# A change to a kernel

A Trainium2 kernel in raw Bass. Each change is traced through the code before it is run; then its result is given, and at the end why.

## The inputs

From the reference program:

~~~python
D_MODEL = 2048
BATCH = 1
SEQ = 256
DEPTH = 1
A_HEADS = 8
A_KV_HEADS = 2
A_HEAD_DIM = 128
IDX_HEADS = 16
IDX_DIM = 64
TOPK_MAX = 256
M_HEADS = 8
M_Q_LORA = 512
M_KV_LORA = 256
M_NOPE = 128
M_ROPE = 64
M_V = 128
D_FF = 5632
CONV_W = 3
ROPE_THETA = 500000.0
ROT_FRACTION = 4
EPS = 1e-6
Q_BLOCK = 128
N_ADA = 6
IN_SIZES = (A_HEADS * A_HEAD_DIM, A_KV_HEADS * A_HEAD_DIM, A_KV_HEADS * A_HEAD_DIM,
            IDX_HEADS * IDX_DIM, IDX_DIM, IDX_HEADS,
            M_Q_LORA, M_KV_LORA, M_ROPE,
            D_MODEL, D_MODEL)
IN_DIM = sum(IN_SIZES)
IDX_W_SCALE = (IDX_HEADS * IDX_DIM) ** -0.5
N_MIXERS = 3
GRID_W = 64
BRANCH_W = D_MODEL
NORM_EPS = 1e-6
POOL_WINDOWS = (2, 4, 8, 16)
N_POOL_GROUPS = 4
POOL_GROUP_DIM = BRANCH_W // N_POOL_GROUPS
GLA_HEADS = 4
GLA_KEY_W = D_MODEL // 2
GLA_VAL_W = BRANCH_W
GLA_DK = GLA_KEY_W // GLA_HEADS
GLA_DV = GLA_VAL_W // GLA_HEADS
GLA_LOWRANK = 16
GLA_TAU = 16.0
GLA_CHUNK = 64
ATTN_HEAD_DIM = 128
ATTN_KV_HEADS = 4
def setup_inputs(seed=0):
    out = dict(first_inputs(seed))
    for name, value in second_inputs(seed + 1).items():
        if name != "x":
            out[name + "_2"] = value
    return out
def setup_inputs(seed=0):
    import zlib
    import numpy as np
    out = dict(_drawn_inputs(seed))
    spreads = {}
    factors = {'g_attn': 8.0,
     'g_ffn': 8.0,
     'b_ada': 5.739,
     'g_qa': 8.0,
     'g_ka': 8.0,
     'g_mq_lat': 8.0,
     'g_mkv_lat': 8.0,
     'g_qm': 8.0,
     'g_km': 8.0,
     'b_conv': 33.552,
     'b_mod_2': 19.59,
     'pool_scale_2': 25.824}
    for name, (base, spread) in spreads.items():
        noise = np.random.default_rng([zlib.crc32(name.encode()), seed]).standard_normal(out[name].shape)
        drawn = base * np.exp(spread * noise) if base else spread * noise
        out[name] = jnp.asarray(drawn.astype(out[name].dtype))
    for name, factor in factors.items():
        out[name] = (out[name] * factor).astype(out[name].dtype)
    return out
~~~

## The kernel

This version passes the check below. Parts that the changes do not touch are left out, as marked.

~~~python
from contextlib import ExitStack
import numpy as np
import concourse.bass as bass
from concourse import mybir
F32 = mybir.dt.float32
F32R = mybir.dt.float32r
I32 = mybir.dt.int32
ALU = mybir.AluOpType
ACT = mybir.ActivationFunctionType
AX = mybir.AxisListType.X
P = 128
D = 2048
S = 256
TOK = S // P
NC = 512
RAW, RING = 8, 4
# ... lines 17 to 34 left out
C_QA, C_KA, C_QI, C_KI, C_MQ, C_MKV, C_GATE = 0, 1024, 1536, 2560, 2640, 3152, 3472
PHASES = {}
_t = _c = 0
for _name, _n, _k in (("in", 7, 8), ("mq", 4, 2), ("mkv", 4, 1), ("gate", 8, 8), ("proj", 8, 4), ("wo", 4, 8),
                      ("up0", 8, 8), ("down0", 4, 8), ("up1", 8, 8), ("down1", 4, 8), ("up2", 6, 8), ("down2", 4, 6),
                      ("pin", 4, 8), ("gp0", 1, 8), ("grp0", 1, 2), ("gp1", 1, 8), ("grp1", 1, 2), ("gp2", 1, 8),
                      ("grp2", 1, 2), ("gp3", 1, 8), ("grp3", 1, 2), ("pout", 4, 8)):
    PHASES[_name] = (_t, _c, _n, _k)
# ... lines 43 to 48 stand in the diff
SH_A, SC_A, SH_F, GT_A, SC_F, GT_F, SH_2, SC_2, GT_2 = range(9)
COLS = [SH_A, SC_A, SH_F, GT_A, SC_F, SH_2, SC_2]
ROWS = [GT_F, GT_2]
REGION_SRC = [(0, 0), (0, 1), (0, 3), (0, 2), (0, 4), (0, 5), (1, 0), (1, 1), (1, 2)]
PAIRS = (4, 4, 3)
# ... lines 54 to 60 stand in the diff
    def link(self, ins):
        self.n += 1
        ins.then_inc(self.sem, 1)
        self.eng.wait_ge(self.sem, self.base + self.n)
# ... lines 65 to 70 left out
def build(nc, A, out):
    ctx = ExitStack()
    with ctx:
        def sb(name, shape, dt=F32, stack=ctx):
            return stack.enter_context(nc.sbuf_tensor(name, shape, dt))
        def sem(name):
            return ctx.enter_context(nc.semaphore(name))
        raw = sb("raw", [P, RAW, 2, NC])
        whi = sb("whi", [P, RING, 2, NC], F32R)
        wlo = sb("wlo", [P, RING, 2, NC], F32R)
        sa_hi = sb("sa_hi", [P, 16, S], F32R)
        sa_lo = sb("sa_lo", [P, 16, S], F32R)
        ada_ring = sb("ada_ring", [P, 2, D])
        ada_acc = sb("ada_acc", [P, D])
        vecs = sb("vecs", [P, NVEC])
        cvec = sb("cvec", [P, 4, 88])
        ident = sb("ident", [P, P])
        ones = sb("ones", [P, P])
        diag = sb("diag", [P, TOK, P])
        cact = sb("cact", [P, 2, 16])
        mod_s = sb("mod_s", [P, 16])
        mod_b = sb("mod_b", [P, 16])
# ... lines 93 to 97 left out
        with ExitStack() as st:
            xs = sb("xs", [P, TOK, D], stack=st)
            start_ring = sb("start_ring", [P, 4, D], stack=st)
            vstage = sb("vstage", [P, 6, P], stack=st)
# ... lines 102 to 107 stand in the diff
            pm = sb("pm", [P, TOK, 400], stack=st)
            p2 = sb("p2", [P, 3072], stack=st)
            mkv = sb("mkv", [P, 2 * H, 256], stack=st)
            gains = sb("gains", [P, 640], stack=st)
            posf = sb("posf", [P, 2, TOK], stack=st)
            tabs = sb("tabs", [P, 2, TOK, 56], stack=st)
# ... lines 114 to 152 left out
        acc = [[ctx.enter_context(nc.psum_tensor(f"acc{a}{b}", [P, NC], F32)) for b in range(TOK)] for a in range(2)]
        M = [ctx.enter_context(nc.psum_tensor(f"misc{a}", [P, NC], F32)) for a in range(4)]
        gates_dram = nc.dram_tensor("gates_dram", (8, P, TOK, NC), F32, kind="Internal").ap()
        raw_landed = [sem(f"raw_landed{i}") for i in range(RAW)]
        hi_ready, lo_ready, tile_used, chunk_evac = sem("hi_ready"), sem("lo_ready"), sem("tile_used"), sem("chunk_evac")
        ada_landed = [sem(f"ada_landed{i}") for i in range(2)]
        start_landed = [sem(f"start_landed{i}") for i in range(4)]
        ada_used, cols_summed, rows_summed, mod_ready, gt_ready = (sem(n) for n in (
            "ada_used", "cols_summed", "rows_summed", "mod_ready", "gt_ready"))
        consts_landed, vec_landed, x_landed, ones_ready = sem("consts_landed"), sem("vec_landed"), sem("x_landed"), sem("ones_ready")
        vec_turned, vec_ready, c_ready = sem("vec_turned"), sem("vec_ready"), sem("c_ready")
        ssq_cleared, xsq_done, ms_ready, sqrt_ready, diag_ready = (sem(n) for n in (
            "ssq_cleared", "xsq_done", "ms_ready", "sqrt_ready", "diag_ready"))
        nrm_turned, nrm_evac, nrm_hi, nrm_lo = sem("nrm_turned"), sem("nrm_evac"), sem("nrm_hi"), sem("nrm_lo")
# ... lines 167 to 186 left out
        W = {n: A[n][0].rearrange("(k p) n -> p k n", p=P) for n in
             ("w_in", "w_mq_up", "w_mkv_up", "w_pa", "w_pb", "w_o", "w_up", "w_down", "pool_w_in_2", "pool_w_out_2")}
        w_grp = A["pool_w_grp_2"][0].rearrange("g (k p) n -> p g k n", p=P)
        ada_src = [A["w_ada"][0].rearrange("(p t) n -> p t n", t=16), A["w_mod_2"][0].rearrange("(p t) n -> p t n", t=16)]
# ... lines 191 to 197 left out
        qiT = mkv
        merged = cv[:, 0:4, :].rearrange("p a n -> p (a n)").rearrange("p (t n) -> p t n", t=TOK)
# ... lines 200 to 205 stand in the diff
        @block.sync
        def _(sp):
            def tile_in(tb, off, src):
# ... lines 209 to 218 stand in the diff
                sp.dma_start(vstage[v:v + n, 0, :],
                             A[name][0, lo:lo + n * P].rearrange("(a b) -> a b", b=P)).then_inc(vec_landed, 16)
            for v, name, n in ((0, "pool_scale_2", 16), (16, "g_mq_lat", 4), (20, "g_mkv_lat", 2)):
                sp.dma_start(vstage[v:v + n, 1, :], A[name][0].rearrange("(a b) -> a b", b=P)).then_inc(vec_landed, 16)
            for j in range(3):
# ... lines 224 to 247 stand in the diff
                    tile_in(t, 0, W["w_mq_up"][:, 2 * k:2 * k + 2, lo:lo + NC])
                    t += 1
            for c in range(4):
                tile_in(t, 0, W["w_mkv_up"][:, 0:2, c * NC:(c + 1) * NC])
                t += 1
            def cut(w, j, c, base=0, first=0):
                return w[:, first + 2 * j:first + 2 * j + 2, bass.ds(c * NC + base, NC)]
            def stream(name, w, base=0, first=0):
                t0, _, n, k = PHASES[name]
# ... lines 257 to 289 left out
            for h in range(2):
                sp.wait_ge(outD, h + 1)
                sp.dma_start(outv[:, 0, h * D // 2:(h + 1) * D // 2], X[:, 0, h * D // 2:(h + 1) * D // 2]).then_inc(storedS, 16)
            sp.wait_ge(storedS, 32)
        @block.gpsimd
        def _(pool):
            nc.gpsimd.memset(ones[:, :], 1.0).then_inc(ones_ready, 1)
            def ada_in(n, off=0):
                src, reg = REGION_SRC[n // 16]
                if n >= 34:
# ... lines 300 to 305 stand in the diff
            pool.dma_start(causal[:, :, :], A["causal"]).then_inc(att_landed, 16)
            col = 0
# ... lines 308 to 324 left out
            pool.dma_start(gt[:, :], A["b_ada"][:, 2 * D:3 * D].broadcast_to([P, D])).then_inc(bias_landed, 16)
            pool.dma_start(X[:, :, :], xv).then_inc(res_landed, 16)
            _, c0, _, _ = PHASES["proj"]
# ... lines 328 to 337 left out
            pool.dma_start(gt[:, :], A["b_ada"][:, 5 * D:6 * D].broadcast_to([P, D])).then_inc(bias_landed, 16)
# ... lines 339 to 345 left out
            pool.dma_start(gt[:, :], A["b_mod_2"][:, 2 * D:3 * D].broadcast_to([P, D])).then_inc(bias_landed, 16)
            pool.wait_ge(p_turned, 8)
            pool.dma_start(fgain, A["final_norm_g_2"].rearrange("(a n) -> a n", a=1).broadcast_to([P, D])).then_inc(fg_landed, 16)
        @block.scalar
        def _(act):
# ... lines 351 to 357 stand in the diff
            norms = [0]
            def sqrt_of_norm():
# ... lines 360 to 362 left out
            pairs = [0]
            def norm_hi(tmpv, hi, k0, npair):
                for b in range(npair):
                    act.wait_ge(nrm_evac, pairs[0] + 1)
                    nc.scalar.copy(hi[:, k0 + 2 * b:k0 + 2 * b + 2, :].rearrange("p a n -> p (a n)"),
                                   tmpv[:, pairs[0] % 2, :]).then_inc(nrm_hi, 1)
                    pairs[0] += 1
            def chunk_of(name, c, i=0, per=1):
                t0, c0, _, k = PHASES[name]
                act.wait_ge(tile_used, i * (per * k) + (t0 + (c + 1) * k))
                return acc[(c0 + c) % 2]
            act.wait_ge(consts_landed, 32)
            nc.scalar.activation(cact[:, :, :], craw[:, :, :], ACT.Silu).then_inc(c_ready, 1)
            act.wait_ge(x_landed, 16)
            act.wait_ge(ssq_cleared, 1)
            for t in range(TOK):
                if t:
# ... lines 380 to 396 stand in the diff
                        dst, ps = pm[:, t, :], pair[t][:, 112:512]
                    elif c < 3:
                        dst, ps = qi[:, t, 8 * (c - 1):8 * c, :], ps.rearrange("p (h d) -> p h d", d=ID)
                    elif c == 3:
                        dst = mql[:, t, :]
                    elif c == 4:
                        dst = pkv[:, t, :]
                    else:
                        dst = pq[:, :, :].rearrange("p (h t) d -> p t h d", t=TOK)[:, t, 4 * (c - 5):4 * (c - 4), :]
                        ps = ps.rearrange("p (h d) -> p h d", d=HD)
                    last = nc.scalar.copy(dst, ps)
                last.then_inc(chunk_evac, 1)
# ... lines 409 to 422 stand in the diff
            for b in range(4):
                act.wait_ge(qi_turned, b + 1)
                nc.scalar.copy(qiT[:, 2 * b:2 * b + 2, :].rearrange("p a n -> p (a n)"), M[b][:, :]).then_inc(qi_evac, 1)
            ahead(33)
# ... lines 427 to 468 left out
            for c in range(4):
# ... lines 470 to 473 left out
                pair = chunk_of("mq", c)
# ... lines 475 to 485 left out
            for c in range(4):
                ahead(t0 + c + 1 + RING)
                pair = chunk_of("mkv", c)
# ... lines 489 to 503 left out
            def gates_out(c, i):
                _, c0, _, _ = PHASES["gate"]
                pair = chunk_of("gate", c, i, 2)
# ... lines 507 to 612 left out
            def up_pair(part, i, shift, first):
# ... lines 614 to 627 left out
                pair = chunk_of(f"up{part}", 2 * shift, i, 2)
# ... lines 629 to 640 left out
                pair = chunk_of(f"up{part}", 2 * shift + 1, i, 2)
# ... lines 642 to 644 left out
            for part, n in enumerate(PAIRS):
# ... lines 646 to 648 left out
                t0, _, _, k = PHASES[f"down{part}"]
# ... lines 650 to 667 left out
            for c in range(4):
# ... lines 669 to 674 left out
                pair = chunk_of("pin", c)
# ... lines 676 to 678 left out
            act.wait_ge(ada_used, 144)
# ... lines 680 to 682 left out
            for n in range(4):
# ... lines 684 to 692 left out
                pair = chunk_of(f"gp{n}", 0)
# ... lines 694 to 709 left out
            act.wait_ge(diag_ready, 5)
            for h in range(2):
                half = slice(h * D // 2, (h + 1) * D // 2)
                nc.scalar.activation(X[:, 1, half], X[:, 1, half], ACT.Copy, scale=rstd[:, 1:2]).then_inc(outA, 1)
# ... lines 714 to 719 left out
        def _(dve):
# ... lines 721 to 723 left out
            def split(tb, off=0):
                if tb >= TILES:
                    return
                dve.wait_ge(hi_ready, tb + 1 + off)
# ... lines 728 to 747 stand in the diff
                dve.wait_ge(cols_summed, summed(r)[1])
                V.tensor_tensor(mod_b[:, :], M[0][:, 0:16], vecs[:, v:v + 16], ALU.add).then_inc(mod_ready, 1)
            def scale_ready(r, v, gain=None):
                dve.wait_ge(cols_summed, summed(r)[1])
                last = V.scalar_tensor_tensor(out=mod_s[:, :], in0=M[0][:, 0:16], scalar=1.0, in1=vecs[:, v:v + 16],
                                              op0=ALU.add, op1=ALU.add)
                if gain is not None:
                    link(last)
                    last = V.tensor_tensor(mod_s[:, :], mod_s[:, :], vecs[:, gain:gain + 16], ALU.mult)
                last.then_inc(mod_ready, 1)
            def gate_ready(r, half, b):
                k = ROWS.index(r)
                dve.wait_ge(bias_landed, 16 * (k + 2))
                dve.wait_ge(rows_summed, 2 * k + half + 1)
                for n in range(2):
                    cols = slice((2 * half + n) * NC, (2 * half + n + 1) * NC)
# ... lines 764 to 770 left out
            def norm_x(squares):
                dve.wait_ge(xsq_done, squares)
                link(V.reduce_sum(rstd[:, 0:TOK], ssq[:, :, :], AX))
                V.tensor_scalar(stat[:, 0, 0:TOK], rstd[:, 0:TOK], 1.0 / D, EPS, ALU.mult, ALU.add).then_inc(ms_ready, 1)
                norms[0] += 1
                dve.wait_ge(sqrt_ready, norms[0])
# ... lines 777 to 783 stand in the diff
                                    hi[:, k0 + 2 * b:k0 + 2 * b + 2, :].rearrange("p a n -> p (a n)").bitcast(F32),
                                    ALU.subtract).then_inc(nrm_lo, 1)
                p0 = pairs[0]
                for b in range(npair):
                    p = p0 + b
                    dve.wait_ge(nrm_turned, p + 1)
                    if b >= 2:
                        dve.wait_ge(nrm_lo, p - 1)
# ... lines 792 to 801 stand in the diff
                        low(b - 1, p - 1)
# ... lines 803 to 836 stand in the diff
                    done[0] += 1
                for _ in range(adas):
                    ada(ada_next[0])
                    ada_next[0] += 1
            ada_next = [16 * SH_F]
            def rope(v, tab, half, tmpv, axis, shape, done=None):
# ... lines 843 to 847 left out
                V.tensor_tensor(b, v2, si, ALU.mult)
                V.tensor_tensor(c, v2, co, ALU.mult)
                link(V.tensor_tensor(d, v1, si, ALU.mult))
                V.tensor_tensor(v1, a, b, ALU.subtract)
                last = V.tensor_tensor(v2, c, d, ALU.add)
                if done is None:
# ... lines 854 to 860 stand in the diff
                last = V.tensor_scalar(tabs[:, 0, t, :], tabs[:, 1, 0, :], posf[:, 1, t:t + 1], None, ALU.mult)
            link(last)
            link(V.tensor_copy(tabs[:, 1, :, :], tabs[:, 0, :, :]))
            kv = tmp[:, 0:224].rearrange("p (a t n) -> p a t n", a=2, t=TOK)
            for a, turn in ((0, 0.25), (1, 0.0)):
                link(V.tensor_scalar(kv[:, a], tabs[:, a, :, :], 1.0 / TWO_PI, turn, ALU.mult, ALU.add))
            link(V.tensor_scalar(kv, kv, ROUND, None, ALU.add))
            link(V.tensor_scalar(kv, kv, ROUND, None, ALU.subtract))
            flat = tabs[:, :, :, :].rearrange("p a t n -> p (a t n)")
            for part in (PI_HI, PI_MID, PI_LO):
# ... lines 871 to 878 stand in the diff
            dve.wait_ge(tab_ready, 1)
            rope(qi, 16, 8, tmp, 2, (TOK, IH))
# ... lines 881 to 883 left out
            V.tensor_copy(kirep[:, :, ID:2 * ID], ki).then_inc(qi_roped, 1)
# ... lines 885 to 890 stand in the diff
            V.tensor_scalar(stat[:, 0, TOK:2 * TOK], rstd[:, TOK:2 * TOK], 1.0 / KVLORA, EPS, ALU.mult, ALU.add).then_inc(ms_ready, 1)
# ... lines 892 to 894 left out
            diagonals(diag, 0)
            diagonals(diag2, TOK).then_inc(diag_ready, 1)
# ... lines 897 to 920 left out
            V.tensor_scalar(hstat[:, 0, 0:4], hstat[:, 0, 0:4], 1.0 / HD, EPS, ALU.mult, ALU.add).then_inc(hs_ms, 1)
            dve.wait_ge(hs_sqrt, 1)
            link(V.reciprocal(hstat[:, 1, 0:4], hstat[:, 1, 0:4]))
            for t in range(TOK):
                for g in range(GROUPS):
                    k = pkv[:, t, g * HD:(g + 1) * HD]
                    last = V.scalar_tensor_tensor(out=k, in0=k, scalar=hstat[:, 1, 2 * t + g:2 * t + g + 1], in1=gains[:, HD:2 * HD],
                                                  op0=ALU.mult, op1=ALU.mult)
# ... lines 929 to 931 left out
            kr = pm[:, :, KVLORA:KVLORA + MROT]
# ... lines 933 to 942 stand in the diff
            ada_begin(GT_A)
            dve.wait_ge(hs_ready, 1)
            km = hstat[:, 0, 36:52].rearrange("p (h t) -> p h t", t=TOK)
            link(V.tensor_tensor(km, km, hstat[:, 0, 52:54].unsqueeze(1).broadcast_to([P, H, TOK]), ALU.add))
            V.tensor_scalar(hstat[:, 0, 4:20], hstat[:, 0, 4:20], 1.0 / HD, EPS, ALU.mult, ALU.add)
            V.tensor_scalar(hstat[:, 0, 20:52], hstat[:, 0, 20:52], 1.0 / MD, EPS, ALU.mult, ALU.add).then_inc(hs_ms, 1)
# ... lines 949 to 1029 left out
            for b in range(2):
                at = slice(4 * b, 4 * b + 4)
                link(V.tensor_copy(sa_hi[:, at, :], oTA[:, at, :]))
                V.tensor_tensor(sa_lo[:, at, :], oTA[:, at, :], sa_hi[:, at, :].bitcast(F32), ALU.subtract).then_inc(o_lo, 1)
# ... lines 1034 to 1037 left out
            dve.wait_ge(cols_summed, summed(GT_A)[1])
            V.tensor_copy(gate_a[:, :], M[0][:, 0:16]).then_inc(mod_ready, 1)
            ada_begin(SC_F)
            dve.wait_ge(o_lo, 4)
            def half(n, side, i=0):
                t0, c0, _, _ = PHASES["proj"]
                dve.wait_ge(tile_used, i * 8 + (t0 + 8 * n + 4 * side + 4))
# ... lines 1045 to 1049 left out
                if side:
                    dve.wait_ge(chunk_evac, i * 2 + (c0 + 2 * n + 2))
                    V.tensor_tensor(merged, merged, gv2, ALU.add).then_inc(m_ready, 1)
                    dve.wait_ge(m_ready, i + (n + 1))
            def merged_lo(n):
                for q in range(2):
                    dve.wait_ge(m_hi, n * 2 + (q + 1))
                    V.tensor_tensor(sb_lo[:, bass.ds(n * 4 + 2 * q, 2), :], bank2(M[q]),
                                    sb_hi[:, bass.ds(n * 4 + 2 * q, 2), :].bitcast(F32), ALU.subtract).then_inc(m_lo, 1)
# ... lines 1059 to 1078 left out
            def gate_a_ready(half):
                dve.wait_ge(bias_landed, 16)
                dve.wait_ge(gate_spread, half + 1)
                for n in range(2):
                    cols = slice((2 * half + n) * NC, (2 * half + n + 1) * NC)
# ... lines 1084 to 1086 left out
            def update(name, c, i=0):
                t0, c0, _, k = PHASES[name]
                dve.wait_ge(tile_used, i * (2 * k) + (t0 + (c + 1) * k))
                cols = bass.ds(i * 2 * NC + c * NC, NC)
# ... lines 1091 to 1094 left out
                V.tensor_tensor(X[:, :, cols], X[:, :, cols], gv2, ALU.add).then_inc(x_updated, 1)
                dve.wait_ge(x_updated, i * 2 + (UPDATES[name] + c + 1))
            t0 = PHASES["wo"][0]
            n = 16 * SC_F + 8
            for c in range(4):
# ... lines 1100 to 1106 stand in the diff
                        n += 1
                    split(t0 + 8 * c + j + RING)
# ... lines 1109 to 1131 left out
            def times(pg):
                dve.wait_ge(cv_done, pg * 2 + 2)
                dve.wait_ge(silu_done, pg + 1)
                V.tensor_tensor(gv[:, :, :], cv[:, 0:4, :], cv[:, 4:8, :], ALU.mult).then_inc(gv_ready, 1)
# ... lines 1136 to 1166 left out
            for part, n in enumerate(PAIRS):
                first = (16 * GT_F, 16 * SH_2 + 8, 16 * GT_2)[part]
# ... lines 1169 to 1181 left out
                t0, _, _, k = PHASES[f"down{part}"]
# ... lines 1183 to 1231 left out
            for n in range(4):
                t0, c0, _, _ = PHASES[f"gp{n}"]
# ... lines 1234 to 1250 left out
            def final_gain(c):
                dve.wait_ge(xsq_done, TOK + 9 + c + 1)
                cols = slice(c * NC, (c + 1) * NC)
# ... lines 1254 to 1269 left out
            V.tensor_scalar(stat[:, 0, 0:TOK], rstd[:, 0:TOK], 1.0 / D, EPS, ALU.mult, ALU.add).then_inc(ms_ready, 1)
            final_gain(3)
            dve.wait_ge(sqrt_ready, norms[0] + 1)
            V.reciprocal(rstd[:, 0:TOK], stat[:, 1, 0:TOK]).then_inc(diag_ready, 1)
            dve.wait_ge(diag_ready, 5)
            for h in range(2):
                half = slice(h * D // 2, (h + 1) * D // 2)
                V.tensor_scalar(X[:, 0, half], X[:, 0, half], rstd[:, 0:1], None, ALU.mult).then_inc(outD, 1)
        @block.tensor
        def _(pe):
            mm = nc.tensor.matmul
            def tile(tb, off, hi, lo, ks, pair, first, last):
                pe.wait_ge(lo_ready, tb + 1 + off)
                for n, k in enumerate(ks):
                    for t in range(TOK):
                        xh, xl = hi[:, k, t * P:(t + 1) * P], lo[:, k, t * P:(t + 1) * P]
                        wh, wl = whi[:, tb % RING, n, :], wlo[:, tb % RING, n, :]
                        mm(pair[t][:, :], xh, wh, start=first and n == 0, stop=False)
                        mm(pair[t][:, :], xh, wl, start=False, stop=False)
                        end = mm(pair[t][:, :], xl, wh, start=False, stop=last and n == 1)
                end.then_inc(tile_used, 1)
            def bank_free(c, i=0, per=1):
                if c >= 2:
                    pe.wait_ge(chunk_evac, i * per + (c - 1))
            def tiles(name, c, js, hi, lo, i=0, per=1, k0=0, wait=None):
                t0, c0, _, k = PHASES[name]
                for j in js:
                    if j == 0:
                        bank_free(c0 + c, i, per)
                    if wait:
                        wait(j)
                    tile(t0 + c * k + j, i * (per * k), hi, lo, (k0 + 2 * j, k0 + 2 * j + 1), acc[(c0 + c) % 2], j == 0, j == k - 1)
            def sum_cols(r):
                pe.wait_ge(ada_used, 16 * (r + 1))
                for b in range(16):
                    last = mm(M[0][:, b:b + 1], ada_acc[:, b * P:(b + 1) * P], ones[:, 0:1], start=True, stop=True)
                last.then_inc(cols_summed, 1)
            def sum_rows(r, half, bank):
                pe.wait_ge(ada_used, 16 * (r + 1))
                for n in range(2):
                    last = mm(M[bank + n][:, :], ones[:, :], ada_acc[:, (2 * half + n) * NC:(2 * half + n + 1) * NC], start=True, stop=True)
                last.then_inc(rows_summed, 1)
            pairs = [0]
            diags = [0]
            def norm_turn(src, npair, scales=lambda k: diag):
                diags[0] += 1
                pe.wait_ge(diag_ready, diags[0])
                for b in range(npair):
                    if b >= 4:
                        pe.wait_ge(nrm_evac, pairs[0] + b - 3)
                    for kk in range(2):
                        for t in range(TOK):
                            k = 2 * b + kk
                            last = mm(M[b % 4][:, kk * S + t * P:kk * S + (t + 1) * P], src(t, k), scales(k)[:, t, :], start=True, stop=True)
                    last.then_inc(nrm_turned, 1)
                pairs[0] += npair
            pe.wait_ge(ones_ready, 1)
            pe.wait_ge(vec_landed, 16 * 13)
            nc.tensor.transpose(M[1][:, 0:P], vstage[:, 0, :], ident[:, :])
            nc.tensor.transpose(M[1][:, P:P + 22], vstage[0:22, 1, :], ident[0:22, 0:22]).then_inc(vec_turned, 1)
# ... lines 1330 to 1352 stand in the diff
                for t in range(TOK):
                    last = nc.tensor.transpose(M[b // 2][:, (b % 2) * S + t * P:(b % 2) * S + (t + 1) * P],
# ... lines 1355 to 1357 left out
            upto(29)
# ... lines 1359 to 1366 left out
            for b in range(4):
                upto(42 + 2 * b)
                if b == 0:
                    pe.wait_ge(nrm_lo, 11)
# ... lines 1371 to 1382 left out
                    last = nc.tensor.transpose(M[0][:, g * S + t * P:g * S + (t + 1) * P], pkv[:, t, g * HD:(g + 1) * HD], ident[:, :])
            last.then_inc(k_turned, 1)
# ... lines 1385 to 1391 stand in the diff
                nc.tensor.transpose(bank[:, P:2 * P], pr[:, s, 1, 0:P], ident[:, :])
                nc.tensor.transpose(bank[:, 2 * P:3 * P], pr[:, s, 1, P:2 * P], ident[:, :]).then_inc(done, 1)
            def weigh(pT, s, v, bank, evac, h, done):
                pe.wait_ge(evac, h + 1)
                mm(bank[:, 0:S], v[0], pT[:, s, 0:S], start=True, stop=False, skip_group_check=True)
                mm(bank[:, P:S], v[1], pT[:, s, S:384], start=False, stop=True, skip_group_check=True).then_inc(done, 1)
# ... lines 1398 to 1431 left out
            def turn_B(s, h):
                pe.wait_ge(B_staged, h + 1)
                for x, v in enumerate((qsB, ksB)):
                    for t in range(TOK):
                        at = slice(x * S + t * P, x * S + (t + 1) * P)
# ... lines 1437 to 1475 left out
            def proj(n, i, first):
                ready = [lambda j, s=s: pe.wait_ge(o_lo, 2 * s + j // 2 + 1) for s in range(2)] if first else [None, None]
                tiles("proj", 2 * n, (0, 1, 2), sa_hi, sa_lo, i, 2, wait=ready[0])
                if not first:
                    merged_turn(i)
                tiles("proj", 2 * n, (3,), sa_hi, sa_lo, i, 2, wait=ready[0])
# ... lines 1482 to 1488 stand in the diff
            def spread_gate(half):
# ... lines 1490 to 1501 left out
            tiles("wo", 0, (6, 7), sb_hi, sb_lo)
            spread_gate(1)
            for c in (1, 2):
                tiles("wo", c, range(8), sb_hi, sb_lo)
            tiles("wo", 3, (0, 1), sb_hi, sb_lo)
# ... lines 1507 to 1513 stand in the diff
                    for b in range(2):
# ... lines 1515 to 1519 left out
            def up_pair(part, i, shift, first, wait=None):
# ... lines 1521 to 1523 left out
                tiles(name, c, range(4), sa_hi, sa_lo, i, 2, wait=wait)
# ... lines 1525 to 1527 left out
                tiles(name, c, range(4, 8), sa_hi, sa_lo, i, 2, wait=wait)
# ... lines 1529 to 1531 left out
                tiles(name, c + 1, range(4, 8), sa_hi, sa_lo, i, 2)
            for part, n in enumerate(PAIRS):
                up_pair(part, 0, 0, True, (lambda j: pe.wait_ge(nrm_lo, 12 + j)) if part == 0 else None)
                peeled = 1
                if part == 1:
# ... lines 1537 to 1543 stand in the diff
                _, c0, nn, _ = PHASES[f"up{part}"]
                name = f"down{part}"
# ... lines 1546 to 1560 left out
                tiles(name, 0, (k - 1,), sb_hi, sb_lo)
                for c in range(1, 4):
                    tiles(name, c, range(k), sb_hi, sb_lo)
# ... lines 1564 to 1570 stand in the diff
                pe.wait_ge(pmat_landed, 16)
                if c >= 2:
# ... lines 1573 to 1580 left out
            for c in range(4):
                wait = (lambda j: pe.wait_ge(nrm_lo, 20 + j)) if c == 0 else None
                tiles("pin", c, range(4), sa_hi, sa_lo, wait=wait)
                if c:
                    pooled(c - 1)
                tiles("pin", c, range(4, 8), sa_hi, sa_lo, wait=wait)
# ... lines 1587 to 1625 left out
def shape_constants():
# ... lines 1627 to 1630 left out
    for g, w in enumerate(WINDOWS):
        lo, hi = np.maximum(q - w // 2, 0), np.minimum(q + w // 2, S)
# ... lines 1633 to 1650 left out
~~~

## The check

Each version is built for the chip and then run in the instruction-level simulator with its race detector on. The run must end, and the outputs must be finite and agree with the reference within bounds. A version can fail by a data race, a semaphore race, a deadlock, NaN or inf, wrong values, a read of memory that it has not written, or a refusal by the build. The simulator fills memory that was never written with NaN and refuses most reads of bytes that still belong to an earlier tile.

## Change 1, to the kernel above

~~~diff
--- before.py
+++ after.py
@@ -43,6 +43,13 @@
     _t += _n * _k
     _c += _n
 TILES = _t
+TOGETHER = 24
+def in_tile(t):
+    if t < TOGETHER:
+        q, r = divmod(t, 6)
+        return r // 2, 2 * q + r % 2
+    return divmod(t, 8)
+IN_PIECES = {t % RAW: t for t in range(TOGETHER) if in_tile(t)[0] == 0}
 V_GATTN, V_GFFN, V_SHA, V_SCA, V_SHF, V_SCF, V_SH2, V_SC2 = range(0, 128, 16)
 V_PSCALE, V_GMQ, V_GMKV = 128, 144, 148
 NVEC = 150
@@ -54,7 +61,7 @@
 UPDATES = {"wo": 0, "down0": 4, "down1": 8, "down2": 12, "pout": 16}
 PI_IN = 3.1415925
 def summed(r):
-    return ("cols", COLS.index(r) + 1) if r in COLS else ("rows", 2 * ROWS.index(r) + 2)
+    return ("cols", COLS.index(r) + 7) if r in COLS else ("rows", 2 * ROWS.index(r) + 2)
 class Order:
     def __init__(self, eng, sem):
         self.eng, self.sem, self.base, self.n = eng, sem, 0, 0
@@ -102,6 +109,7 @@
             craw = sb("craw", [P, 2, 16], stack=st)
             start_tmp = sb("start_tmp", [P, 2, 512], stack=st)
             sqdump = sb("sqdump", [P, D], stack=st)
+            start_acc = sb("start_acc", [P, D], stack=st)
         with ExitStack() as st:
             pq = sb("pq", [P, 2 * H, HD], stack=st)
             pkv = sb("pkv", [P, TOK, 512], stack=st)
@@ -200,6 +208,8 @@
         gv2 = gv[:, :, :].rearrange("p a n -> p (a n)").rearrange("p (t n) -> p t n", t=TOK)
         fgain = cv[:, :, :].rearrange("p a n -> p (a n)")
         lat_tmp = tmp[:, 0:1024].rearrange("p (a n) -> p a n", a=2)
+        def banks(chunk):
+            return [M[2], M[3]] if chunk == 2 else acc[chunk % 2]
         def bank2(m):
             return m[:, :].rearrange("p (a n) -> p a n", a=2)
         block = ctx.enter_context(nc.Block())
@@ -209,10 +219,16 @@
                 if tb >= RAW:
                     sp.wait_ge(lo_ready, tb - RAW + 1 + off)
                 sp.dma_start(raw[:, tb % RAW, :, :], src).then_inc(raw_landed[tb % RAW], 16)
+            def start_in(n):
+                q, r, j = n // 8, n // 4 % 2, n % 4
+                if n >= 4:
+                    sp.wait_ge(ada_used, n - 3)
+                sp.dma_start(start_ring[:, n % 4, :].rearrange("p (a n) -> p a n", a=4),
+                             ada_src[0][:, 4 * j:4 * j + 4, r * D + q * NC:r * D + (q + 1) * NC]).then_inc(start_landed[n % 4], 16)
             sp.dma_start(craw[:, 0, :], A["c"][0].rearrange("(p t) -> p t", t=16)).then_inc(consts_landed, 16)
             sp.dma_start(craw[:, 1, :], A["c_2"][0].rearrange("(p t) -> p t", t=16)).then_inc(consts_landed, 16)
-            for j in range(4):
-                sp.dma_start(start_ring[:, j, :], ada_src[0][:, j, 0:D]).then_inc(start_landed[j], 16)
+            for n in range(4):
+                start_in(n)
             sp.dma_start(ident[:, :], A["identity"]).then_inc(vec_landed, 16)
             for v, name, lo, n in ((V_GATTN, "g_attn", 0, 16), (V_GFFN, "g_ffn", 0, 16), (V_SHA, "b_ada", 0, 32),
                                    (V_SHF, "b_ada", 3 * D, 32), (V_SH2, "b_mod_2", 0, 32)):
@@ -224,24 +240,26 @@
                 sp.dma_start(vstage[0:88, 2 + j, :], A["w_conv"][0, j].rearrange("(a b) -> a b", b=P)).then_inc(vec_landed, 16)
             sp.dma_start(vstage[0:88, 5, :], A["b_conv"][0].rearrange("(a b) -> a b", b=P)).then_inc(vec_landed, 16)
             sp.dma_start(xs[:, :, :], xv).then_inc(x_landed, 16)
-            for first, trips, lo in ((4, 3, 0), (16, 4, D)):
-                with sp.Fori(0, trips) as i:
-                    for j in range(4):
-                        sp.wait_ge(ada_used, i * 4 + (first + j - 3))
-                        sp.dma_start(start_ring[:, j, :],
-                                     ada_src[0][:, bass.ds(i * 4 + (first % 16 + j), 1), lo:lo + D]
-                                     .rearrange("p a n -> p (a n)")).then_inc(start_landed[j], 16)
+            for n in range(4, 8):
+                start_in(n)
             cols = [None, C_QI, C_QI + NC, C_MQ, C_KA, C_QA, C_QA + NC]
-            t = 0
-            for c in range(7):
-                for k in range(8):
-                    wk = W["w_in"][:, 2 * k:2 * k + 2, :]
-                    if c:
-                        tile_in(t, 0, wk[:, :, cols[c]:cols[c] + NC])
-                    else:
-                        sp.dma_start(raw[:, t, :, 0:432], wk[:, :, C_GATE - 432:C_GATE]).then_inc(raw_landed[t], 16)
-                        sp.dma_start(raw[:, t, :, 432:512], wk[:, :, C_KI:C_KI + 80]).then_inc(raw_landed[t], 16)
-                    t += 1
+            n = 8
+            for t in range(56):
+                c, k = in_tile(t)
+                wk = W["w_in"][:, 2 * k:2 * k + 2, :]
+                if c:
+                    tile_in(t, 0, wk[:, :, cols[c]:cols[c] + NC])
+                else:
+                    if t >= RAW:
+                        sp.wait_ge(lo_ready, t - RAW + 1)
+                    sp.dma_start(raw[:, t % RAW, :, 0:432], wk[:, :, C_GATE - 432:C_GATE]).then_inc(raw_landed[t % RAW], 16)
+                    sp.dma_start(raw[:, t % RAW, :, 432:512], wk[:, :, C_KI:C_KI + 80]).then_inc(raw_landed[t % RAW], 16)
+                if t < 18:
+                    for _ in range(3 if t % 6 == 5 else 1):
+                        start_in(n)
+                        n += 1
+            assert n == 32
+            t = 56
             for c in range(4):
                 lo = min(2 * MD * c, 8 * MD - NC)
                 for k in range(2):
@@ -300,6 +318,7 @@
                     pool.wait_ge(ada_used, n - 1 + off)
                 tile = ada_src[src][:, bass.ds(off + n % 16, 1), reg * D:(reg + 1) * D].rearrange("p a n -> p (a n)")
                 pool.dma_start(ada_ring[:, n % 2, :], tile).then_inc(ada_landed[n % 2], 16)
+            pool.wait_ge(nrm_lo, 6)
             ada_in(32)
             ada_in(33)
             pool.wait_ge(nrm_lo, 8)
@@ -351,7 +370,7 @@
             def split(tb, off=0):
                 if tb >= TILES:
                     return
-                act.wait_ge(raw_landed[tb % RAW], 16 * (tb // RAW + 2) + off * 2)
+                act.wait_ge(raw_landed[tb % RAW], 16 * (tb // RAW + 1 + (tb >= IN_PIECES[tb % RAW])) + off * 2)
                 if tb >= RING:
                     act.wait_ge(tile_used, tb - RING + 1 + off)
                 nc.scalar.copy(whi[:, tb % RING, :, :], raw[:, tb % RAW, :, :]).then_inc(hi_ready, 1)
@@ -380,17 +399,20 @@
                     act.wait_ge(xsq_done, t)
                 nc.scalar.activation(sqdump[:, :], xs[:, t, :], ACT.Square, accum_out=ssq[:, t, 0:1]).then_inc(xsq_done, 1)
             sqrt_of_norm()
-            for t in range(RING):
-                split(t)
-            norm_hi(start_tmp, sa_hi, 0, 8)
+            for q in range(4):
+                norm_hi(start_tmp, sa_hi, 4 * q, 2)
+                if q < 3:
+                    for t in range(6 * q, 6 * q + 6):
+                        split(t)
             order = Order(act, act_order)
-            done = [RING]
+            done = [18]
             def ahead(n):
                 while done[0] < n:
                     split(done[0])
                     done[0] += 1
             def evac_in(c):
-                pair = chunk_of("in", c)
+                act.wait_ge(tile_used, 20 + 2 * c if c < 3 else 8 * c + 8)
+                pair = banks(c)
                 for t in range(TOK):
                     ps = pair[t][:, :]
                     if c == 0:
@@ -409,14 +431,14 @@
                 act.wait_ge(chunk_evac, c + 1)
             def square_sum(v, dst, at):
                 return nc.scalar.activation(dump[:, at:at + v.shape[-1]], v, ACT.Square, accum_out=dst)
-            ahead(12)
+            ahead(24)
             evac_in(0)
             for t in range(TOK):
                 order.link(square_sum(pm[:, t, 0:KVLORA], rstd[:, TOK + t:TOK + t + 1], 0))
+            ahead(26)
+            evac_in(1)
             act.wait_ge(ang_ready, 1)
             nc.scalar.activation(tabs[:, :, :, :], tabs[:, :, :, :], ACT.Sin).then_inc(tab_ready, 1)
-            ahead(20)
-            evac_in(1)
             ahead(28)
             evac_in(2)
             ahead(32)
@@ -728,20 +750,14 @@
                 V.tensor_tensor(wlo[:, tb % RING, :, :], raw[:, tb % RAW, :, :], whi[:, tb % RING, :, :].bitcast(F32),
                                 ALU.subtract).then_inc(lo_ready, 1)
             def ada_begin(r):
-                if r:
-                    kind, count = summed(r - 1)
-                    dve.wait_ge(cols_summed if kind == "cols" else rows_summed, count)
+                kind, count = summed(r - 1)
+                dve.wait_ge(cols_summed if kind == "cols" else rows_summed, count)
                 link(V.memset(ada_acc[:, :], 0.0))
             def ada(n, off=0):
                 src = REGION_SRC[n // 16][0]
-                if n < 32:
-                    dve.wait_ge(start_landed[n % 4], 16 * (n // 4 + 1) + off * 4)
-                    tile = start_ring[:, n % 4, :]
-                else:
-                    dve.wait_ge(ada_landed[n % 2], 16 * ((n - 32) // 2 + 1) + off * 8)
-                    tile = ada_ring[:, n % 2, :]
-                if n:
-                    dve.wait_ge(ada_used, n + off)
+                dve.wait_ge(ada_landed[n % 2], 16 * ((n - 32) // 2 + 1) + off * 8)
+                tile = ada_ring[:, n % 2, :]
+                dve.wait_ge(ada_used, n + off)
                 V.scalar_tensor_tensor(out=ada_acc[:, :], in0=tile, scalar=cact[:, src, bass.ds(off + n % 16, 1)],
                                        in1=ada_acc[:, :], op0=ALU.mult, op1=ALU.add).then_inc(ada_used, 1)
             def shift_ready(r, v):
@@ -777,7 +793,7 @@
                 link(V.reciprocal(rstd[:, 0:TOK], stat[:, 1, 0:TOK]))
                 diagonals(diag, 0).then_inc(diag_ready, 1)
             pairs = [0]
-            def norm_lo(tmpv, hi, lo, k0, npair, scale, bias):
+            def norm_lo(tmpv, hi, lo, k0, npair, scale, bias, turned=(0, 1, 2, 3)):
                 def low(b, p):
                     dve.wait_ge(nrm_hi, p + 1)
                     V.tensor_tensor(lo[:, k0 + 2 * b:k0 + 2 * b + 2, :].rearrange("p a n -> p (a n)"), tmpv[:, p % 2, :],
@@ -792,10 +808,10 @@
                     for kk in range(2):
                         k = 2 * b + kk
                         if bias is None:
-                            last = V.tensor_scalar(tmpv[:, p % 2, kk * S:(kk + 1) * S], M[b % 4][:, kk * S:(kk + 1) * S],
+                            last = V.tensor_scalar(tmpv[:, p % 2, kk * S:(kk + 1) * S], M[turned[b % len(turned)]][:, kk * S:(kk + 1) * S],
                                                    scale[:, k:k + 1], None, ALU.mult)
                         else:
-                            last = V.tensor_scalar(tmpv[:, p % 2, kk * S:(kk + 1) * S], M[b % 4][:, kk * S:(kk + 1) * S],
+                            last = V.tensor_scalar(tmpv[:, p % 2, kk * S:(kk + 1) * S], M[turned[b % len(turned)]][:, kk * S:(kk + 1) * S],
                                                    scale[:, k:k + 1], bias[:, k:k + 1], ALU.mult, ALU.add)
                     last.then_inc(nrm_evac, 1)
                     if b:
@@ -803,34 +819,44 @@
                 low(npair - 1, p0 + npair - 1)
                 pairs[0] += npair
                 dve.wait_ge(nrm_lo, pairs[0])
+            def start_ada(n):
+                q, r, j = n // 8, n // 4 % 2, n % 4
+                dve.wait_ge(start_landed[n % 4], 16 * (n // 4 + 1))
+                if j:
+                    dve.wait_ge(ada_used, n)
+                elif q:
+                    dve.wait_ge(cols_summed, 2 * q + r - 1)
+                for a in range(4):
+                    tile, w = start_ring[:, n % 4, a * NC:(a + 1) * NC], cact[:, 0, 4 * j + a:4 * j + a + 1]
+                    sums = (ada_acc, start_acc)[r][:, a * NC:(a + 1) * NC]
+                    if j:
+                        last = V.scalar_tensor_tensor(out=sums, in0=tile, scalar=w, in1=sums, op0=ALU.mult, op1=ALU.add)
+                    else:
+                        last = V.tensor_scalar(sums, tile, w, None, ALU.mult)
+                last.then_inc(ada_used, 1)
             V.memset(ssq[:, :, :], 0.0).then_inc(ssq_cleared, 1)
-            ada_begin(SH_A)
             dve.wait_ge(c_ready, 1)
-            ada(0)
-            ada(1)
-            ada(2)
-            ada(3)
-            with dve.Fori(0, 3) as i:
-                for j in range(4):
-                    ada(4 + j, i * 4)
-            dve.wait_ge(vec_turned, 1)
-            V.tensor_copy(vecs[:, :], M[1][:, 0:NVEC]).then_inc(vec_ready, 1)
-            dve.wait_ge(vec_turned, 2)
-            V.tensor_copy(cvec[:, :, :].rearrange("p a n -> p (a n)"), M[2][:, 0:352]).then_inc(vec_ready, 1)
-            dve.wait_ge(vec_ready, 2)
-            shift_ready(SH_A, V_SHA)
-            ada_begin(SC_A)
-            with dve.Fori(0, 4) as i:
-                for j in range(4):
-                    ada(16 + j, i * 4)
-            norm_x(TOK)
-            scale_ready(SC_A, V_SCA, V_GATTN)
-            dve.wait_ge(mod_ready, 2)
-            for t in range(RING):
-                split(t)
-            norm_lo(start_tmp, sa_hi, sa_lo, 0, 8, mod_s, mod_b)
-            ada_begin(SH_F)
-            done = [RING]
+            for q in range(4):
+                for n in range(8 * q, 8 * q + 8):
+                    if q and n % 8 < 6:
+                        split(6 * q - 6 + n % 8)
+                    start_ada(n)
+                if q == 0:
+                    dve.wait_ge(vec_turned, 1)
+                    V.tensor_copy(vecs[:, :], M[1][:, 0:NVEC]).then_inc(vec_ready, 1)
+                    dve.wait_ge(vec_turned, 2)
+                    V.tensor_copy(cvec[:, :, :].rearrange("p a n -> p (a n)"), M[2][:, 0:352]).then_inc(vec_ready, 1)
+                    dve.wait_ge(vec_ready, 2)
+                    norm_x(TOK)
+                at = slice(4 * q, 4 * q + 4)
+                dve.wait_ge(cols_summed, 2 * q + 2)
+                V.tensor_tensor(mod_b[:, at], M[0][:, 4 * q:4 * q + 4], vecs[:, V_SHA + 4 * q:V_SHA + 4 * q + 4], ALU.add).then_inc(mod_ready, 1)
+                link(V.scalar_tensor_tensor(out=mod_s[:, at], in0=M[0][:, 16 + 4 * q:20 + 4 * q], scalar=1.0,
+                                            in1=vecs[:, V_SCA + 4 * q:V_SCA + 4 * q + 4], op0=ALU.add, op1=ALU.add))
+                V.tensor_tensor(mod_s[:, at], mod_s[:, at], vecs[:, V_GATTN + 4 * q:V_GATTN + 4 * q + 4], ALU.mult).then_inc(mod_ready, 1)
+                dve.wait_ge(mod_ready, 2 * q + 2)
+                norm_lo(start_tmp, sa_hi, sa_lo, 4 * q, 2, mod_s[:, at], mod_b[:, at], (1, 0))
+            done = [18]
             def ahead(n, adas=0):
                 while done[0] < n:
                     split(done[0])
@@ -854,7 +880,9 @@
                     link(last)
                 else:
                     last.then_inc(done, 1)
-            ahead(12, 2)
+            ahead(20)
+            ada_begin(SH_F)
+            ahead(22, 1)
             dve.wait_ge(att_landed, 16 * 7)
             link(V.tensor_copy(posf[:, 1, :], posf[:, 0, :].bitcast(I32)))
             for t in range(TOK):
@@ -871,8 +899,7 @@
                 link(V.scalar_tensor_tensor(out=flat, in0=tmp[:, 0:224], scalar=-part, in1=flat, op0=ALU.mult, op1=ALU.add))
             link(V.tensor_scalar(tabs[:, 0, :, :], tabs[:, 0, :, :], TWO_PI / 4, None, ALU.add))
             V.tensor_scalar(flat, flat, PI_IN, -PI_IN, ALU.min, ALU.max).then_inc(ang_ready, 1)
-            ahead(14, 1)
-            for n in (17, 20, 23, 26, 28):
+            for n in (23, 24, 26, 28):
                 ahead(n, 1)
             ahead(29)
             dve.wait_ge(chunk_evac, 3)
@@ -885,6 +912,7 @@
             link(V.tensor_scalar(pm[:, :, 384:400], pm[:, :, 384:400], float(IH * ID) ** -0.5, None, ALU.mult))
             ahead(32, 1)
             ahead(34, 1)
+            ahead(36, 1)
             ahead(37)
             dve.wait_ge(xsq_done, TOK + 1)
             V.tensor_scalar(stat[:, 0, 0:TOK], rstd[:, 0:TOK], 1.0 / QLORA, EPS, ALU.mult, ALU.add)
@@ -933,10 +961,8 @@
             link(V.tensor_tensor(kbase[:, :, :], kr, gains[:, 448 + NOPE:640].unsqueeze(1).broadcast_to([P, TOK, MROT]), ALU.mult))
             rope(kbase[:, :, :].unsqueeze(2), 24, 32, tmp, 2, (TOK, 1), kbase_ready)
             dve.wait_ge(kbase_ready, 1)
-            ahead(60, 1)
-            ahead(62, 1)
-            ahead(64, 1)
-            ahead(66, 1)
+            for n in (60, 61, 62, 63, 64, 66):
+                ahead(n, 1)
             assert ada_next[0] == 16 * GT_A, ada_next[0]
             ahead(72)
             shift_ready(SH_F, V_SHF)
@@ -1100,7 +1126,7 @@
                 for j in range(8):
                     if c == 0 and j == 3:
                         merged_lo(3)
-                        dve.wait_ge(mod_ready, 4)
+                        dve.wait_ge(mod_ready, 10)
                         diagonals_of_gate(0)
                     if j in ((1, 4), (1, 4, 6), (1, 4, 6), ())[c]:
                         ada(n)
@@ -1330,23 +1356,47 @@
             for j in range(4):
                 last = nc.tensor.transpose(M[2][:, 88 * j:88 * (j + 1)], vstage[0:88, 2 + j, :], ident[0:88, 0:88])
             last.then_inc(vec_turned, 1)
-            sum_cols(SH_A)
-            pe.wait_ge(mod_ready, 1)
-            sum_cols(SC_A)
-            pe.wait_ge(mod_ready, 2)
-            norm_turn(lambda t, k: xs[:, t, k * P:(k + 1) * P], 8)
             at = [0]
             def upto(n):
                 while at[0] < n:
                     t = at[0]
                     if t < PHASES["mq"][0]:
-                        tiles("in", t // 8, (t % 8,), sa_hi, sa_lo, wait=(lambda j: pe.wait_ge(nrm_lo, j + 1)) if t < 8 else None)
+                        c, k = in_tile(t)
+                        if k == 0 and c == 2:
+                            pe.wait_ge(vec_ready, 2)
+                        elif k == 0:
+                            bank_free(c)
+                        if t < TOGETHER:
+                            pe.wait_ge(nrm_lo, k + 1)
+                        tile(t, 0, sa_hi, sa_lo, (2 * k, 2 * k + 1), banks(c), k == 0, k == 7)
                     elif t < PHASES["mkv"][0]:
                         c, j = divmod(t - PHASES["mq"][0], 2)
                         tiles("mq", c, (j,), lat_hi, lat_lo)
                     else:
                         tiles("mkv", t - PHASES["mkv"][0], (0,), lat_hi, lat_lo, k0=4)
                     at[0] += 1
+            for q in range(4):
+                for r, sums in enumerate((ada_acc, start_acc)):
+                    if q and r == 0:
+                        pe.wait_ge(nrm_evac, 2 * q)
+                    pe.wait_ge(ada_used, 8 * q + 4 * r + 4)
+                    for b in range(4):
+                        for a in range(4):
+                            last = mm(M[0][:, 16 * r + 4 * q + b:16 * r + 4 * q + b + 1], sums[:, a * NC + b * P:a * NC + (b + 1) * P],
+                                      ones[:, 0:1], start=a == 0, stop=a == 3)
+                    last.then_inc(cols_summed, 1)
+                pe.wait_ge(mod_ready, 2 * q + 2)
+                if q == 0:
+                    pe.wait_ge(diag_ready, 1)
+                for b in range(2):
+                    for kk in range(2):
+                        for t in range(TOK):
+                            k = 4 * q + 2 * b + kk
+                            last = mm(M[1 - b][:, kk * S + t * P:kk * S + (t + 1) * P], xs[:, t, k * P:(k + 1) * P], diag[:, t, :],
+                                      start=True, stop=True)
+                    last.then_inc(nrm_turned, 1)
+                upto(6 * q + 6)
+            pairs[0], diags[0] = 8, 1
             upto(28)
             pe.wait_ge(qi_roped, 1)
             for b in range(8):
@@ -1385,7 +1435,7 @@
             upto(68)
             pe.wait_ge(k_evac, 1)
             sum_cols(SH_F)
-            pe.wait_ge(mod_ready, 3)
+            pe.wait_ge(mod_ready, 9)
             def turn_probs(pr, s, bank, ready, h, done):
                 pe.wait_ge(ready, h + 1)
                 nc.tensor.transpose(bank[:, 0:P], pr[:, s, 0, 0:P], ident[:, :])
@@ -1482,7 +1532,7 @@
                 tiles("proj", 2 * n + 1, range(4), sa_hi, sa_lo, i, 2, k0=8, wait=ready[1])
             sum_cols(GT_A)
             proj(0, 0, True)
-            pe.wait_ge(mod_ready, 4)
+            pe.wait_ge(mod_ready, 10)
             with pe.Fori(0, 3) as i:
                 proj(1, i, False)
             pe.wait_ge(m_lo, 6)
@@ -1507,7 +1557,7 @@
             sum_cols(SC_F)
             tiles("wo", 3, range(2, 8), sb_hi, sb_lo)
             pe.wait_ge(gt_ready, 2)
-            pe.wait_ge(mod_ready, 5)
+            pe.wait_ge(mod_ready, 11)
             norm_turn(lambda t, k: X[:, t, k * P:(k + 1) * P], 8)
             def turn(side):
                 for q in range(2):
@@ -1537,7 +1587,7 @@
                     up_pair(part, 0, 1, False)
                     pe.wait_ge(cv_done, 2 * 5 + 1)
                     sum_cols(SH_2)
-                    pe.wait_ge(mod_ready, 6)
+                    pe.wait_ge(mod_ready, 12)
                     peeled = 2
                 with pe.Fori(0, n - peeled) as i:
                     up_pair(part, i, peeled, False)
@@ -1564,7 +1614,7 @@
                 if part == 1:
                     pe.wait_ge(cv_done, 2 * (4 * part + n) - 1)
                     sum_cols(SC_2)
-                    pe.wait_ge(mod_ready, 7)
+                    pe.wait_ge(mod_ready, 13)
             norm_turn(lambda t, k: X[:, t, k * P:(k + 1) * P], 8)
             def pooled(c):
                 pe.wait_ge(chunk_evac, PHASES["pin"][1] + c + 1)
~~~

### Trace

1. The hunks in order.
- `TOGETHER`, `in_tile`, `IN_PIECES`: tile order of the first 24 tiles.
- `summed`: cols counts +7 instead of +1.
- `start_acc`: 8192 bytes per partition, start stack.
- `banks`: chunk 2 goes to M[2], M[3].
- Sync: `start_in` feeds `start_ring`, interleaved with weight tiles.
- Gpsimd: `nrm_lo` 6 before `ada_in(32)`.
- Scalar: split threshold, norm/split interleave, `evac_in` waits.
- Vector: `start_ada`, per-quarter mod and `norm_lo`, `turned`, moved ada calls.
- Tensor: quarter loop, new `upto`, `mod_ready` constants +6.

2. Tile order. `divmod(t, 6)` gives t=0,1 chunk 0 k=0,1; t=2,3 chunk 1; t=4,5 chunk 2; t=6 chunk 0 k=2; t=23 chunk 2 k=7; t=24 gives (3,0). Chunk 0 holds t=0,1,6,7,12,13,18,19, residues mod 8 of 0,1,6,7,4,5,2,3. Every raw slot therefore has exactly one two-piece tile.

3. Can a split pass early? The threshold is `16 * (tb // RAW + 1 + (tb >= IN_PIECES[tb % RAW]))`. Slot 0: t=0 needs 32, t=8 needs 48. Slot 2: t=2 16, t=10 32, t=18 64, t=26 80. Each equals the total issued so far, and the next fill waits `lo_ready, t - RAW + 1`, also in the two-piece branch. Later tiles have the old +2. Closed.

4. `start_in(n)`. Slot n%4, and n≥4 waits `ada_used, n - 3`, meaning start_ada(n-4) finished. n=4 waits 1; n=31 waits 28. `start_landed` needs 16*(n//4+1), with no second fill in flight on one semaphore. Count: 8 first, then three groups of 5+3, giving 32, so the assert holds. Source and destination are both [128,4,512].

5. Values of the modulation. The slice `a * NC` of the sum holds rows t=4j+a weighted by `cact[:, 0, 4j+a]`. j=0 initialises with `tensor_scalar`, so no memset is needed. The tensor engine adds the four a-slices for block b with start at a=0, stop at a=3, into column 16r+4q+b. That is feature block 4q+b. `start` clears bits over the bank, not data; groups run one after another, so finished columns keep their values, as the Trainium skill's PSUM page states. Closed.

6. Is a sum overwritten while read? For q≥1, r=0, j=0 waits `cols_summed` 2q-1, and r=1 waits 2q. At q=1: 1 guards `ada_acc`, 2 guards `start_acc`. At q=3: 5 and 6. Those are the previous reads of each buffer. Within a half, j≥1 waits `ada_used, n`. Only the last of four Vector instructions increments, and the Vector queue is strict FIFO by the skill's TensorE page. The four slices are disjoint, and each four precede an incremented one.

7. M[0] holds column sums and also norm transposes. Tensor waits `mod_ready` 2q+2 before the transposes; Vector's two increments follow its reads of M[0]. Before the next sums, `nrm_evac` 2q: at q=1, both pairs evacuated. Pair b=0 goes to M[1], b=1 to M[0]; `turned=(1, 0)` agrees. M[1] first held the vector transpose, read by Vector before mod_ready 1. Only the current quarter's columns are read, so losing earlier ones is harmless. No same-bank pair is left unordered.

8. Norm pieces. Per q, `norm_hi(…, 4 * q, 2)` and `norm_lo(…, 4 * q, 2, mod_s[:, at]…)` use local scale columns 0..3 and hi index 4q+2b. Pair numbers run 2q, 2q+1. Does losing `b >= 2` expose start_tmp? Each call ends with `dve.wait_ge(nrm_lo, pairs[0])`, after `nrm_hi` for each slot, so both readers are done. `mod_s` is linked, then `mod_ready` waited at 2q+2.

9. Tensor tiles. `nrm_lo, k + 1` matches pair k. Chunk 2 starts at t=4 after `vec_ready` 2, since M[2] held the cvec transposes. Chunk 3 reuses acc[1] after `chunk_evac` 2; chunk 4 reuses acc[0] after 3. Evac waits: chunk 0 ends at t=19, value 20; chunk 1 at 21, 22; chunk 2 at 23, 24; chunk 3 at 32. All match. The next writer of M[2], M[3] comes after `qi_roped`, which Vector gives after `chunk_evac` 3.

10. Deadlock over the quarter loop. Tensor in q=0 runs tiles 0..5, needing lo_ready 6. Vector gives split(5) at n=13, after start_ada(12), which needs cols_summed 2, already given. Scalar split(4) waits tile_used 1, satisfied by tile 0. Sync issues tile t before start_in(8+…), while Vector takes split(0) then start_ada(8): same order. t=8 waits lo_ready 1; t=14 waits 7, split(6) at n=16, whose start_in(16) follows t=6. Start_in(22) waits ada_used 19, needing split(8), issued earlier. Middle and last trips (t=12..17, n=24..31) repeat this.

11. After the loop. Scalar split(23) waits tile_used 20; Vector `ahead(20)` then `ahead(22, 1)` gives lo_ready 22. Scalar `ahead(26)` needs tile_used 22 and `evac_in(1)` 22, both met before `ang_ready`. Split(26) needs 23, after Vector's `ahead(23)`. Vector's `ahead(29)` needs hi_ready 29: Scalar `evac_in(2)` needs tile_used 24, split(28) needs 25. No cycle.

12. Counts. start_ada gives ada_used 32, and ada(32) waits 32. cols_summed ends at 8; `summed(SH_F)` is 9, and `ada_begin(SH_F)` waits 8. mod_ready ends at 8 instead of 2, and printed waits move by 6. Ada calls for SH_F: formerly 2+1+5+2+4 plus two in left-out lines, 16; now 1+4+3+6 plus those two, 16. The assert holds. `diags` 1 and `pairs` 8 match the replaced `norm_turn`.

13. Aliasing of the start stack. `start_acc` is last read at cols_summed 8. Scalar's evacuations follow tile_used 20, Pool's loads into the later stack follow `nrm_lo, 8`, and Vector's writes follow its last norm_lo. `ada_ring` is outside that stack. The start stack grows from 64640 to 72832 bytes; printed permanent tensors add 127192, total 200024 against about 212992, with only lines 93 to 97 unseen.

14. Left-out Vector lines may hold further `mod_ready` waits before later norms; they do not print, so nothing rests on them. The riskiest new access is the tensor engine reusing M[0] for sums and transposes. It is closed by `pe.wait_ge(nrm_evac, 2 * q)` and `pe.wait_ge(mod_ready, 2 * q + 2)`. No fault follows from the printed lines, so a pass is forecast.

Verdict before the run: it passes the check (chance of passing: 84 in 100).

### Result

The version passed the check.

## Why change 1 passed

A near version failed with a data race:

~~~text
PsumBankConflict: PSUM bank conflict (core 0): DVE READ(misc0) and the earlier PE WRITE(misc0) both use PSUM bank 4, partitions 0-31, and nothing orders them: the earlier instruction is PE instruction #35 and engine DVE is only synchronized with PE instructions through #22.
Prior Instruction I-8034 :  PE Matmult out=[dt.float32@misc0_set+19:[[512, 128], [1, 1]]] in=[dt.float32@ones_set:[[128, 128], [1, 1]], dt.float32@start_acc_set+384:[[2048, 128], [1, 128]]] start_tensor_calc=True stop_tensor_calc=False tile_size=(128, 128) tile_position=(0, 0) 
[cut]
~~~

From that version to this one:

~~~diff
--- before.py
+++ after.py
@@ -850,7 +850,6 @@
                     norm_x(TOK)
                 at = slice(4 * q, 4 * q + 4)
-                dve.wait_ge(cols_summed, 2 * q + 1)
+                dve.wait_ge(cols_summed, 2 * q + 2)
                 V.tensor_tensor(mod_b[:, at], M[0][:, 4 * q:4 * q + 4], vecs[:, V_SHA + 4 * q:V_SHA + 4 * q + 4], ALU.add).then_inc(mod_ready, 1)
-                dve.wait_ge(cols_summed, 2 * q + 2)
                 link(V.scalar_tensor_tensor(out=mod_s[:, at], in0=M[0][:, 16 + 4 * q:20 + 4 * q], scalar=1.0,
                                             in1=vecs[:, V_SCA + 4 * q:V_SCA + 4 * q + 4], op0=ALU.add, op1=ALU.add))
~~~

`M[0]` is one PSUM bank holding both halves of the modulation sums. The shift sums go to columns `4q` to `4q+3`, and the scale sums to columns `16+4q` to `19+4q`. Tensor waits only for `ada_used` between the two halves, so it may write the scale columns as soon as `start_acc` is full. Vector stays out of the bank because `dve.wait_ge(cols_summed, 2 * q + 2)` stands before its first read of `M[0]`, the `mod_b` add.

The near version let that add go at `2 * q + 1`, after the shift half alone. Its columns differ from those being written, but the bank and partitions are the same. The message shows it: the PE write is `misc0_set+19`, which is 16+3, fed from `start_acc_set+384`, so it is `r = 1`, `b = 3`, `a = 0` of quarter 0. The DVE read named beside it is likely the `mod_b` add, because the remaining reads already waited for 2. The deciding rule is in the message and on the Trainium skill's PSUM page: two engines on one bank and quadrant must be ordered, whatever the columns.

The later direction is held by `pe.wait_ge(mod_ready, 2 * q + 2)` before the transposes and `pe.wait_ge(nrm_evac, 2 * q)` before the next sums.

On a chip. No chip run of this version is shown, and a pass in the simulator leaves that open.

The trace in hindsight. The forecast was right. Step 7 is the deciding one, but it is incomplete. It closes Tensor's reuse of `M[0]` after Vector's reads, then says "No same-bank pair is left unordered". That is true, yet it never tests Vector's first read against Tensor's `r = 1` sums and never quotes `dve.wait_ge(cols_summed, 2 * q + 2)`. Step 14 picks the right bank and likewise omits that wait.

The tile orders, thresholds, 32 start tiles, 16 SH_F calls and 200024 bytes recount correctly.

The space total in step 13 leaves lines 93 to 97 open, and step 14 leaves unseen `mod_ready` waits open. The pass settles both for the check.

To carry over. When sums for two vectors are put in different columns of one PSUM bank and finished in stages, check that in each stage the reader's first wait covers the last matmul that the writer may issue into that bank without waiting for the reader, not only the matmuls whose columns it reads.
